# A change to a kernel

A Trainium2 kernel in raw Bass. Each change is traced through the code before it is run; then its result is given, and at the end why.

## The inputs

From the reference program:

~~~python
D_MODEL = 1024
BATCH = 1
SEQ = 128
DEPTH = 2
DEC_BATCH = 1
DEC_SEQ = 256
PAST_LEN = 128
GRID_W = 64
MOD_CHUNKS = 6
EPS = 1e-6
POOL_WIDTH = D_MODEL // 2
POOL_GROUPS = 4
POOL_GROUP_W = POOL_WIDTH // POOL_GROUPS
POOL_WINDOWS = (2, 4, 8, 16)
N_Q_HEADS = 8
N_KV_HEADS = 2
GQA_GROUP = N_Q_HEADS // N_KV_HEADS
HEAD_DIM = 64
ATTN_WIDTH = N_Q_HEADS * HEAD_DIM
KV_WIDTH = N_KV_HEADS * HEAD_DIM
WINDOW = 128
BLOCK = 128
ROPE_BASE = 10000.0
ATTN_SCALE = HEAD_DIM ** -0.5
SSD_HEADS = 16
SSD_HEADDIM = 64
SSD_INNER = SSD_HEADS * SSD_HEADDIM
SSD_GROUPS = 2
HEADS_PER_GROUP = SSD_HEADS // SSD_GROUPS
D_STATE = 128
CONV_W = 5
CHUNK = 128
CONV_CH = SSD_INNER + 2 * SSD_GROUPS * D_STATE
N_BRANCH = 3
D_FF = 4 * D_MODEL
IN_SIZES = (POOL_WIDTH, ATTN_WIDTH, KV_WIDTH, KV_WIDTH, SSD_INNER, CONV_CH, 2 * SSD_HEADS, N_BRANCH * D_MODEL)
IN_COLS = sum(IN_SIZES)
kernel_name = "hybrid_pool_swa_ssd_prefix_dit_step"
~~~

The reference program's inputs, by name, type and shape:

~~~text
x_prompt: float32 [1, 128, 1024]
x_sample: float32 [1, 256, 1024]
cache_k: float32 [1, 2, 128, 2, 64]
cache_v: float32 [1, 2, 128, 2, 64]
state_ssd: float32 [1, 2, 2, 16, 64, 128]
c: float32 [1, 1024]
c_ctx: float32 [1024]
w_mod: float32 [2, 1024, 6144]
b_mod: float32 [2, 6144]
norm1_g: float32 [2, 1024]
norm2_g: float32 [2, 1024]
w_in: float32 [2, 1024, 6944]
pool_w: float32 [2, 4, 128, 128]
pool_scale: float32 [2, 512]
w_pool_o: float32 [2, 512, 1024]
q_norm_g: float32 [2, 64]
k_norm_g: float32 [2, 64]
attn_sink: float32 [2, 8]
w_attn_o: float32 [2, 512, 1024]
conv_w: float32 [2, 5, 1536]
conv_b: float32 [2, 1536]
dt_bias: float32 [2, 2, 16]
a_log: float32 [2, 2, 16]
d_skip: float32 [2, 16]
ssd_norm_g: float32 [2, 1024]
w_ssd_o: float32 [2, 1024, 1024]
w_out: float32 [2, 1024, 1024]
w_mlp1: float32 [2, 1024, 4096]
w_mlp2: float32 [2, 4096, 1024]
~~~

## The kernel

This version passes the check below. Parts that the changes do not touch are left out, as marked.

~~~python
from contextlib import ExitStack
import numpy as np
import concourse.bass as bass
from concourse import mybir
F32 = mybir.dt.float32
F32R = mybir.dt.float32r
ALU = mybir.AluOpType
ACT = mybir.ActivationFunctionType
AX_X = mybir.AxisListType.X
P = 128
D = 1024
KT = D // P
DEPTH = 2
CTX = 128
LAT = 256
T = CTX + LAT
TT = T // P
# ... lines 18 to 26 left out
HG = 8
INNER = 1024
# ... lines 29 to 37 left out
CVW = CTX + 2 + LAT
PPW = 8 + CTX + 8 + LAT + 8
SEG = ((0, CTX), (CTX, T))
# ... lines 41 to 72 left out
ORDER = unit_order()
UNIT = {u: n for n, u in enumerate(ORDER)}
# ... lines 75 to 77 left out
STEP_ENDS, LOADS, SPLIT = [], [], []
# ... lines 79 to 85 left out
SPLIT_AT = {u: n for n, u in enumerate(SPLIT)}
# ... lines 87 to 127 left out
for _name, _n in (("ident", P), ("upper", P), ("lower", P), ("ones", P), ("mask1", P), ("mask2", P),
                  ("rope", 2 * 2 * HD), ("edge", 4 * 16), ("comb", 16), ("eps", 1), ("slot", 10), ("after", P)):
# ... lines 130 to 132 left out
def constants():
# ... lines 134 to 147 left out
    for t in range(2):
        pos = t * P + r
        for half, at in enumerate((pos // GRID_W, pos % GRID_W)):
# ... lines 151 to 156 left out
    for g, w in enumerate(WINDOWS):
# ... lines 158 to 163 left out
    put("eps", np.full((P, 1), EPS, np.float32))
# ... lines 165 to 169 left out
def backbone_step(nc, consts, x_prompt, x_sample, cache_k, cache_v, state_ssd, c, c_ctx, w_mod, b_mod, norm1_g,
# ... lines 171 to 193 left out
    with ExitStack() as ctx:
# ... lines 195 to 199 left out
        def sem(name):
            return ctx.enter_context(nc.semaphore(name))
# ... lines 202 to 216 left out
        xbuf = sb("xbuf", [P, TT, INNER])
# ... lines 218 to 224 left out
        tb = sb("tb", [P, 4, 392])
# ... lines 226 to 231 left out
        modcs = sb("modc", [P, DEPTH, 48, 2])
        coefs = sb("coef", [P, DEPTH, 2, KT, 2])
# ... lines 234 to 236 left out
        small = sb("small", [P, 112])
# ... lines 238 to 248 left out
        comb, eps = const("comb"), const("eps")
# ... lines 250 to 263 left out
        ew = arena_s[:, 0:2048].rearrange("p (b h i) -> p b h i", b=2, h=HG)
# ... lines 265 to 276 left out
        mtmp = tb[:, 2, 0:T]
# ... lines 278 to 282 left out
        adt_slots = tb[:].rearrange("p a b -> p (a b)")[:, 0:6 * P]
        acs_part = tb[:].rearrange("p a b -> p (a b)")[:, 0:6 * P]
        log_slots = tb[:].rearrange("p a b -> p (a b)")[:, 6 * P:12 * P]
        spread = blo_low[:].rearrange("p k t -> p (k t)")[:, 0:8 * P].rearrange("p (b h i) -> p b h i", b=2, h=4)
        ytmp = tb[:].rearrange("p a b -> p (a b)")[:, 0:512]
        def columns(l):
            pcol = pcols[:, l, :]
            return (pcol[:, 0:60].rearrange("p (w j) -> p w j", w=CONV_W), pcol[:, 60:72], pcol[:, 72:80], pcol[:, 80:88],
                    pcol[:, 88:92], pcol[:, 92:100], pcol[:, 100:148])
        qg, kg, sink = bcast[:, 0:64], bcast[:, 64:128], bcast[:, 128:136]
        dtb, alog, dskip = bcast[:, 136:168], bcast[:, 168:200], bcast[:, 200:216]
        (dtr, dtv, dta, dte, dtw, dtl, dtm, dtd, dtf, adt, acs, eac, etot, wdec) = [dts[:, i] for i in range(14)]
# ... lines 295 to 300 stand in the diff
        raw_loaded = [sem(f"raw_loaded{i}") for i in range(RAW)]
        hi_ready, lo_ready, gemm_step = sem("hi_ready"), sem("lo_ready"), sem("gemm_step")
        const_loaded, x_loaded, param_loaded, column_loaded = (sem("const_loaded"), sem("x_loaded"), sem("param_loaded"),
                                                               sem("column_loaded"))
# ... lines 305 to 310 left out
        t_ready, h_row, h_hi, h_ready, coef_ready = sem("t_ready"), sem("h_row"), sem("h_hi"), sem("h_ready"), sem("coef_ready")
# ... lines 312 to 334 left out
                                                            sem("ydiag_done"), sem("y_free"))
        state_loaded, state_staged, state_out = sem("state_loaded"), sem("state_staged"), sem("state_out")
        zs_ready, yz_ready, ysq_ready, yn_ready, ytrans, ssd_hi, ssd_ready = (sem("zs_ready"), sem("yz_ready"),
                          sem("ysq_ready"), sem("yn_ready"), sem("ytrans"), sem("ssd_hi"), sem("ssd_ready"))
# ... lines 339 to 345 stand in the diff
        kv_out, out_staged, out_stored, ytm_done = sem("kv_out"), sem("out_staged"), sem("out_stored"), sem("ytm_done")
        dve_link, pool_link, kvd_ready, act_free = sem("dve_link"), sem("pool_link"), sem("kvd_ready"), sem("act_free")
        block = ctx.enter_context(nc.Block())
        def step_end(l, name, i, m=None):
            u = UNIT[l, name, i]
            return STEP_ENDS[u] if m is None else STEP_ENDS[u] - STEPS_OF.get(name, 2) + m + 1
        def split_end(l, name, i):
            u = UNIT[l, name, i]
            return min(len([v for v in SPLIT if v <= u]) - 1 + WS, len([v for v in SPLIT if v <= u + RAW - 2]))
        def freed(tile):
            l, name, i = tile
            if name == "kvd":
# ... lines 358 to 382 left out
        def _(sp):
# ... lines 384 to 386 left out
            sp.dma_start(xbuf[:, 0, :], x_prompt.rearrange("b s d -> (b s) d")).then_inc(x_loaded, 16)
            sp.dma_start(xbuf[:, 1:3, :], x_sample.rearrange("b (t s) d -> s (b t) d", s=P)).then_inc(x_loaded, 16)
            def issue(l, name, i, src, width):
                u = UNIT[l, name, i]
# ... lines 391 to 429 left out
            for l in range(DEPTH):
# ... lines 431 to 435 left out
                for kq in range(4):
                    u = UNIT[l, "kvd", kq]
# ... lines 438 to 465 left out
                for r, (load, name, i) in enumerate(rounds):
# ... lines 467 to 472 left out
                for name, n in SSD_FILL:
                    for i in range(name == "gaa", n):
                        (gate_unit if name in GATES else out_unit)(name, i)
                        first_mod2("fill", fills.index((name, i)))
                    if name == "gaa":
# ... lines 478 to 484 stand in the diff
                for n in range(2):
                    for kq in range(4):
                        wide(l, "z", 4 * n + kq, w_in_r, l * D + kq * 256, C_Z + n * 512)
                for i in range(2, 4):
                    gate_unit("gsb", i)
# ... lines 490 to 511 left out
            for b in range(4):
                cols = slice(b * 256, b * 256 + 256)
                sp.wait_ge(out_staged, 2 * b + 2)
                sp.dma_start(y_prompt.rearrange("b s d -> (b s) d")[:, cols], xbuf[:, 0, cols]).then_inc(out_stored, 16)
                sp.dma_start(y_sample.rearrange("b (t s) d -> s (b t) d", s=P)[:, :, cols], xbuf[:, 1:3, cols])\
# ... lines 517 to 519 left out
        def _(pe):
# ... lines 521 to 523 left out
            for k in range(KT):
                if k >= 4:
                    pe.wait_ge(x_mlp, k - 3)
                for t in range(TT):
                    last = nc.tensor.transpose(bank[k % 4][:, tm_cols(t)], xbuf[:, t, tm_cols(k)], ident)
# ... lines 529 to 533 left out
            for l in range(DEPTH):
# ... lines 535 to 540 left out
                def halves(u):
                    pe.wait_ge(lo_ready, SPLIT_AT[u] + 1)
                    return whi[:, SPLIT_AT[u] % WS, :], wlo[u % RAW]
                def gemm_cm(name, i, hi, lo, k0, first, last, cols=T, between=None):
                    uh, ul = (w.rearrange("p (k n) -> p k n", k=4) for w in halves(UNIT[l, name, i]))
# ... lines 546 to 555 left out
                def gemm_tm(name, i, cols):
                    kq = i % 4
                    uh, ul = (w.rearrange("p (k n) -> p k n", k=2)[:, :, 0:cols] for w in halves(UNIT[l, name, i]))
# ... lines 559 to 567 left out
                def gemm_mod(of, name, i):
                    n, kq = i // 4, i % 4
                    u = UNIT[of, name, i]
# ... lines 571 to 593 left out
                def stats(of, norm, k_range):
                    summed = of or norm
                    for k in k_range:
# ... lines 597 to 600 left out
                        nc.tensor.matmul(ybank[:, 0:T], ones, sq_sum if summed and k < SUMMED else tb[:, k % 2, 0:T],
# ... lines 602 to 618 left out
                for kq in range(4):
                    pe.wait_ge(h_ready, l * 2 * KT + 2 * kq + 2)
                    gemm_tm("kvd", kq, KVD_COLS)
# ... lines 622 to 625 left out
                def x_transposes(j):
# ... lines 627 to 629 left out
                    src = tb[:, 2 + j % 2, 0:CVW] if j < 8 else bc_cm[:, j - 8, :]
                    for t, (a, b) in enumerate(CV):
# ... lines 632 to 764 left out
                for g in range(2):
# ... lines 766 to 784 left out
                    for t, (a, b) in enumerate(CV):
# ... lines 786 to 831 left out
                for i in range(2, 4):
                    gemm_cm("gsb", i, ahi, alo, 4 * (i % 2), i % 2 == 0, i % 2 == 1)
# ... lines 834 to 838 left out
                for k in range(KT):
                    if k >= 4:
                        pe.wait_ge(ssd_ready, l * KT + k - 3)
                    for t in range(TT):
                        ins = nc.tensor.transpose(spare[k % 4][:, tm_cols(t)], xbuf[:, t, tm_cols(k)], ident)
# ... lines 844 to 897 left out
        def _(act):
            act.wait_ge(const_loaded, 48)
            for n, name in enumerate(("ident", "mask1", "mask2")):
# ... lines 901 to 908 left out
            def weights_to(end):
                while split[0] < end:
                    n = split[0]
                    u = SPLIT[n]
                    act.wait_ge(raw_loaded[u % RAW], LOADS[u])
                    if n >= WS:
                        act.wait_ge(gemm_step, STEP_ENDS[SPLIT[n - WS]])
                    src, dst = raw[u % RAW], whi[:, n % WS, :]
                    if ORDER[u][1] == "kvd":
                        src, dst = (w.rearrange("p (k n) -> p k n", k=2)[:, :, 0:KVD_COLS] for w in (src, dst))
                    nc.scalar.copy(dst, src).then_inc(hi_ready, 1)
                    split[0] += 1
            for l in range(DEPTH):
                convw, convb, n1col, n2col, pscol, ssdcol, bmcol = columns(l)
                def ahead(name, i):
                    weights_to(split_end(l, name, i))
                def done(name, i, m=None, of=l):
                    act.wait_ge(gemm_step, step_end(of, name, i, m))
                def squares(of, norm, k):
# ... lines 928 to 931 left out
                    if k >= 2 and of == norm == 0:
                        act.wait_ge(sq_used, k - 1)
                    elif k >= 2:
                        act.wait_ge(sq_summed, (of * 2 + norm - 1) * (SUMMED - 1) + max(k - 2, 1))
# ... lines 936 to 950 stand in the diff
                        ins = nc.scalar.activation(ahi[k][:, a:b], xT[:, k, a:b], ACT.Copy, scale=coefs[:, l, 1, k, v:v + 1])
                    ins.then_inc(h_hi, 1)
                def mod_rows(of, part):
                    name = ("mod1", "mod2")[part]
# ... lines 955 to 964 left out
                def root(norm, dst):
                    act.wait_ge(sq_used, KT + (l * 2 + norm) * (KT + 1 - SUMMED))
                    nc.scalar.activation(dst, ybank[:, 0:T], ACT.Sqrt, bias=eps, scale=1.0 / D).then_inc(root_ready, 1)
# ... lines 968 to 973 left out
                root(0, tb[:, 0, 0:T])
                if l == 0:
                    mod_rows(0, 0)
                for kq in range(4):
                    weights_to(SPLIT_AT[UNIT[l, "kvd", kq]] + 1)
                    h_rows((2 * kq, 2 * kq + 1))
                ahead("kvd", 3)
                for t in range(TT):
                    done("kvd", 3, t)
                    src = bank[BANKS[l, "kvd", t][0]]
# ... lines 984 to 987 left out
                nc.scalar.activation(dte, dta, ACT.Exp, scale=-1.0).then_inc(dt_act, 1)
# ... lines 989 to 995 left out
                ahead("q", 3)
                for t in range(TT):
                    done("q", 3, t)
                    nc.scalar.activation(rtmp[:, t, 512:640], qk[:, t, 512:640], ACT.Square).then_inc(qksq_ready, 1)
                    nc.scalar.activation(rtmp[:, t, 0:512], bank[BANKS[l, "q", t][0]][:], ACT.Square).then_inc(qksq_ready, 1)
                    nc.scalar.copy(qk[:, t, 0:512], bank[BANKS[l, "q", t][0]][:]).then_inc(qkv_ready, 1)
                def conv_in(b):
                    ahead("xbc", 2 * b + 1)
# ... lines 1004 to 1011 left out
                def first_tap(b):
                    for j in (2 * b, 2 * b + 1):
# ... lines 1014 to 1018 left out
                        nc.scalar.activation(tb[:, 2 + j % 2, 0:CVW], cpad[:, j % 2, 0:CVW], ACT.Identity, bias=convb[:, j:j + 1],
                                             scale=convw[:, 0, j:j + 1]).then_inc(tap_ready, 1)
                def conv_out(b):
                    for j in (2 * b, 2 * b + 1):
                        act.wait_ge(conv_ready, l * 12 + j + 1)
                        dst = tb[:, 2 + j % 2, 0:CVW] if j < 8 else bc_cm[:, j - 8, :]
                        nc.scalar.activation(dst, tb[:, 2 + j % 2, 0:CVW], ACT.Silu).then_inc(silu_ready, 1)
                def x_copies(b):
                    for j in (2 * b, 2 * b + 1):
                        act.wait_ge(xtm_done, l * 10 + j + 1)
                        src = seg_ps[:, j % 2, 0:T].rearrange("p (t n) -> p t n", t=TT)
                        dst = xbuf[:, :, tm_cols(j)] if j < 8 else b_tm[:, :, tm_cols(j - 8)]
                        nc.scalar.copy(dst, src).then_inc(xtm_ready, 1)
                def pool_in(b):
                    ahead("pool", 2 * b + 1)
# ... lines 1034 to 1039 left out
                def kdup_rows():
                    act.wait_ge(qkrot_ready, l + 1)
                    act.wait_ge(param_loaded, (l + 1) * 9 * 16)
                    for n, src in enumerate((qk[:, 1, 512:640], qk[:, 2, 512:640], kvc[:, 0, :], qk[:, 0, 512:640])):
# ... lines 1044 to 1055 left out
                ahead("xbc", 0)
                act.wait_ge(qkss_ready, l + 1)
                nc.scalar.activation(rsq, ssq, ACT.Sqrt, bias=eps, scale=1.0 / HD).then_inc(qkroot_ready, 1)
# ... lines 1059 to 1070 left out
                def prob_exp(i):
# ... lines 1072 to 1075 left out
                    for h in range(2):
                        nc.scalar.activation(prob[:, h, 0:n], seg_ps[:, h, 0:n], ACT.Exp, bias=nbias[:, h:h + 1], scale=SCALE,
                                             accum_out=den[:, h:h + 1]).then_inc(probs_exp, 1)
# ... lines 1079 to 1084 left out
                def pool_round(g):
                    act.wait_ge(pmix_done, l * 4 + g + 1)
                    src = bank[BANKS[l, "pmix", g][0]]
                    nc.scalar.activation(bhi[g][:, :], src[:, 0:T], ACT.Copy, scale=pscol[:, g:g + 1]).then_inc(pmix_hi, 1)
                filler = [(name, i) for name, n in POOL_FILL + SSD_FILL for i in range(n)]
                filled = [0]
                def gate_rows(name, i):
                    for m in range(2):
# ... lines 1093 to 1097 left out
                        elif name == "gsb":
# ... lines 1099 to 1106 left out
                        nc.scalar.activation(dst, bank[BANKS[l, name, tile][0]][:, 0:T], ACT.Tanh, scale=0.5)\
                            .then_inc(gate_ready, 1)
                def fill(n=1, between=None):
                    for _ in range(n):
                        name, i = filler[filled[0]]
                        filled[0] += 1
                        ahead(name, i)
# ... lines 1114 to 1132 left out
                nc.scalar.activation(acs_part, acsT, ACT.Copy, scale=full_part).then_inc(acsT_ready, 1)
# ... lines 1134 to 1140 left out
                def seg_copy(g, t):
# ... lines 1142 to 1145 left out
                    nc.scalar.copy(ew[:, (g + t) % 2].rearrange("p h i -> p (h i)"), seg_ps[:].rearrange("p b n -> p (b n)"))\
                        .then_inc(seg_taken, 1)
                def seg_exp(g, t):
                    act.wait_ge(seg_taken, (l * 2 + g) * 6 + 2 * t + 2)
                    rows = ew[:, (g + t) % 2].rearrange("p h i -> p (h i)")
# ... lines 1151 to 1155 left out
                for g in range(2):
# ... lines 1157 to 1173 left out
                    keep(5, stage[:, 0, :], stT_ready, (l * 2 + g) * 2 + 1)
                    keep(6, stage[:, 1, :], state_staged, (l * 2 + g) * 2 + 1)
                    keep(7, stage[:, 0, :], stT_ready, (l * 2 + g) * 2 + 2)
                    seg_exp(g, 2)
# ... lines 1178 to 1185 stand in the diff
                        i = 3 * n + t
                        done("z", 4 * n + 3, t)
                        if i >= 2:
                            act.wait_ge(yz_ready, l * 6 + i - 1)
# ... lines 1190 to 1202 stand in the diff
                gate_rows("gsb", 3)
                for k in range(KT):
                    act.wait_ge(ytrans, l * KT + k + 1)
                    spare = (seg_ps[:, 0, :], seg_ps[:, 1, :], ybank, aux)[k % 4]
                    nc.scalar.activation(ahi[k][:, :], spare[:, 0:T], ACT.Copy, scale=ssdcol[:, k:k + 1]).then_inc(ssd_hi, 1)
                for b in range(4):
                    ahead("so", 2 * b + 1)
                    for m in range(2):
                        act.wait_ge(merged_full, l * KT + 2 * b + m + 1)
                        nc.scalar.activation(bhi[2 * b + m][:, :], merged[:, 2 * b + m, :], ACT.Copy, scale=0.5).then_inc(m_hi, 1)
                act.wait_ge(modc_ready, l * 2 + 2)
                nc.scalar.copy(ahi_all[:, :, T:T + 2], modcs[:, l, 24:32, :]).then_inc(shift_hi, 1)
                for b in range(4):
                    ahead("wo", 2 * b + 1)
# ... lines 1217 to 1219 left out
                ahead("mlp", 0)
                root(1, rstd2)
                def out_rows(k_range):
                    for k in k_range:
                        act.wait_ge(ytm_done, k + 1)
                        src = (seg_ps[:, 0, :], seg_ps[:, 1, :], ybank, aux)[k % 4]
                        nc.scalar.copy(xbuf[:, :, tm_cols(k)], src[:, 0:T].rearrange("p (t n) -> p t n", t=TT))\
                            .then_inc(out_staged, 1)
                for q in range(4):
                    for b in range(4):
                        if l + 1 < DEPTH and (q, b) == (1, 3):
                            mod_rows(l + 1, 0)
                        ahead("mlp", 16 * q + 2 * b + 1)
                        for m in range(2):
# ... lines 1234 to 1238 left out
                            row = tb[:, 2 + k % 2, 0:T]
                            for v, (c, d) in enumerate(SEG):
                                ins = nc.scalar.activation(row[:, c:d], tb[:, k % 2, c:d], ACT.Relu, bias=hbias[:, k % 2, v:v + 1])
                            ins.then_inc(relu_ready, 1)
                            act.wait_ge(relu_ready, n + 1)
                            nc.scalar.activation(bhi[k][:, :], row, ACT.Square).then_inc(hid_hi, 1)
                        if l + 1 < DEPTH and q == 0 and b == 2:
                            column_copy(l + 1)
                    for b in range(4):
                        ahead("mlp", 16 * q + 8 + 2 * b + 1)
# ... lines 1249 to 1256 left out
        def _(dve):
# ... lines 1258 to 1266 left out
            def weights_to(end):
                while split[0] < end:
                    n = split[0]
                    u = SPLIT[n]
                    dve.wait_ge(hi_ready, n + 1)
                    full, top, rest = raw[u % RAW], whi[:, n % WS, :], wlo[u % RAW]
                    if ORDER[u][1] == "kvd":
                        full, top, rest = (w.rearrange("p (k n) -> p k n", k=2)[:, :, 0:KVD_COLS] for w in (full, top, rest))
                    nc.vector.tensor_tensor(rest, full, top.bitcast(F32), ALU.subtract).then_inc(lo_ready, 1)
                    split[0] += 1
            for l in range(DEPTH):
                convw, convb, n1col, n2col, pscol, ssdcol, bmcol = columns(l)
                modc, coef = modcs[:, l], coefs[:, l]
                def ahead(name, i):
                    weights_to(split_end(l, name, i))
                def done(name, i, m=None):
                    dve.wait_ge(gemm_step, step_end(l, name, i, m))
                def norm_rows():
                    rstd = tb[:, 0, 0:T]
                    dve.wait_ge(root_ready, l * 2 + 1)
                    link(nc.vector.reciprocal(rstd, rstd))
                    def scaled(k):
                        nc.vector.tensor_tensor(tb[:, 1 + k % 3, 0:T], xT[:, k, :], rstd, ALU.mult).then_inc(t_ready, 1)
                    for k in range(3):
# ... lines 1291 to 1296 stand in the diff
                            .then_inc(h_ready, 1)
                        if k + 3 < KT:
                            dve.wait_ge(h_ready, l * 2 * KT + k + 1)
                            scaled(k + 3)
                        if k % 2:
                            weights_to(SPLIT_AT[UNIT[l, "kvd", k // 2]] + 1)
                def scaled_lo(k):
                    dve.wait_ge(h_hi, (l * 2 + 1) * KT + k + 1)
                    for v, (a, b) in enumerate(SEG):
                        ins = nc.vector.scalar_tensor_tensor(alo[k][:, a:b], xT[:, k, a:b], coef[:, 1, k, v:v + 1],
                                                             ahi[k][:, a:b].bitcast(F32), ALU.mult, ALU.subtract)
                    ins.then_inc(h_ready, 1)
                def modulation(of, part):
# ... lines 1310 to 1315 left out
                    nc.vector.tensor_tensor(modcs[:, of, a:b, :].rearrange("p (n j) v -> p n j v", j=4),
                                            aux[:, at:at + 8 * n].rearrange("p (j n v) -> p n j v", j=4, v=2),
                                            bm[:, a:b].rearrange("p (n j) -> p n j", j=4).unsqueeze(3)
                                            .to_broadcast([P, n, 4, 2]), ALU.add)\
# ... lines 1320 to 1323 left out
                    nc.vector.scalar_tensor_tensor(coefs[:, of, part], modcs[:, of, s:s + 8, :], 1.0,
                                                   gain.unsqueeze(2).to_broadcast([P, KT, 2]), ALU.add, ALU.mult)                        .then_inc(coef_ready, 1)
# ... lines 1326 to 1335 left out
                link(nc.vector.tensor_scalar(nsink, sink, -1.0, None, ALU.mult))
                ahead("kvd", 3)
                def conv(channels):
                    for j in channels:
                        dve.wait_ge(tap_ready, l * 12 + j + 1)
                        row, src = tb[:, 2 + j % 2, 0:CVW], cpad[:, j % 2, :]
                        for w in range(1, CONV_W):
                            ins = nc.vector.scalar_tensor_tensor(row, src[:, w:w + CVW], convw[:, w, j:j + 1], row, ALU.mult, ALU.add)
# ... lines 1344 to 1346 left out
                def qk_norm():
                    dve.wait_ge(qksq_ready, (l + 1) * 6)
                    heads = [P, TT, NQK, HD]
                    nc.vector.tensor_reduce(ssq, rtmp.rearrange("p t (h d) -> p t h d", d=HD), AX_X, ALU.add).then_inc(qkss_ready, 1)
                    ahead("xbc", 1)
# ... lines 1352 to 1354 left out
                    for t in range(TT):
                        link(nc.vector.tensor_tensor(qkh[:, t], qkh[:, t], rsq[:, 10 * t:10 * t + 10].unsqueeze(2)
                                                     .to_broadcast([P, NQK, HD]), ALU.mult))
                    for t in range(TT):
                        nc.vector.tensor_tensor(qkh[:, t, 0:8], qkh[:, t, 0:8], qg.unsqueeze(1).to_broadcast([P, 8, HD]), ALU.mult)
                        ins = nc.vector.tensor_tensor(qkh[:, t, 8:10], qkh[:, t, 8:10], kg.unsqueeze(1).to_broadcast([P, 2, HD]),
                                                      ALU.mult)
                    ins.then_inc(qkn_ready, 1)
                    dve.wait_ge(qkn_ready, l + 1)
                def qk_rope():
                    qkh = qk.rearrange("p t (h d) -> p t h d", d=HD)
                    rt = rtmp.rearrange("p t (h d) -> p t h d", d=HD)
                    for t in (1, 2):
# ... lines 1368 to 1370 left out
                        nc.vector.tensor_tensor(rt[:, 0], qkh[:, t], rope[:, t - 1, 0:1, :].to_broadcast([P, NQK, HD]), ALU.mult)
                        for j in range(2):
                            half = s[:, :, j, :].unsqueeze(1).to_broadcast([P, NQK, 2, 16])
                            ins = nc.vector.tensor_tensor(turned[:, :, j, :].rearrange("p (h a) i -> p h a i", a=2),
                                                          x[:, :, 1 - j, :].rearrange("p (h a) i -> p h a i", a=2), half, ALU.mult)
                        link(ins)
                        ins = nc.vector.tensor_tensor(qkh[:, t], rt[:, 0], rt[:, t], ALU.add)
# ... lines 1378 to 1380 left out
                def softplus():
# ... lines 1382 to 1384 left out
                    nc.vector.tensor_tensor(by_t(dtv), by_t(dtr), wide(dtb), ALU.add).then_inc(dt_step, 1)
                    dve.wait_ge(dt_step, l * 4 + 1)
                    nc.vector.scalar_tensor_tensor(dta, dtv, -1.0, dtv, ALU.mult, ALU.max).then_inc(dt_step, 1)
                    dve.wait_ge(dt_act, l * 4 + 1)
                    nc.vector.tensor_scalar(dtw, dte, 1.0, None, ALU.add).then_inc(dt_step, 1)
                    dve.wait_ge(dt_step, l * 4 + 3)
                    link(nc.vector.tensor_scalar(dtm, dtw, 1.0, None, ALU.is_equal))
                    link(nc.vector.scalar_tensor_tensor(dtd, dtw, -1.0, dtm, ALU.add, ALU.add))
                    link(nc.vector.reciprocal(dtd, dtd))
                    dve.wait_ge(dt_act, l * 4 + 3)
                    link(nc.vector.tensor_tensor(dtl, dtl, dtd, ALU.mult))
                    link(nc.vector.tensor_tensor(dtl, dtl, dtm, ALU.add))
                    link(nc.vector.tensor_tensor(dtl, dtl, dte, ALU.mult))
                    link(nc.vector.scalar_tensor_tensor(dta, dtv, 0.0, dtl, ALU.max, ALU.add))
                    link(nc.vector.scalar_tensor_tensor(by_t(adt), by_t(dta), -1.0, wide(dtf[:, 0:32]), ALU.mult, ALU.mult))
                    nc.vector.tensor_scalar(dtm, dta, 1.2e-38, None, ALU.max).then_inc(dt_step, 1)
                def slot_columns():
# ... lines 1402 to 1405 left out
                    nc.vector.tensor_scalar(log_slots.rearrange("p (i s h) -> p i s h", s=8, h=4)[:, :, 2:4, :], each(dtw, 2), -1.0,
                                            None, ALU.mult).then_inc(adt_ready, 1)
                softplus()
                ahead("q", 3)
                ahead("xbc", 0)
                qk_norm()
                ahead("pool", 0)
                conv((0, 1))
                ahead("pool", 1)
                qk_rope()
                ahead("xbc", 2)
                ahead("xbc", 3)
# ... lines 1418 to 1420 left out
                def head_max(i):
# ... lines 1422 to 1425 left out
                    nc.vector.scalar_tensor_tensor(nbias, nmax, SCALE, nsink[:, 2 * hp:2 * hp + 2], ALU.mult, ALU.min)\
                        .then_inc(nbias_ready, 1)
                    dve.wait_ge(nbias_ready, l * 12 + i + 1)
                    nc.vector.tensor_tensor(sadd, nbias, sink[:, 2 * hp:2 * hp + 2], ALU.add).then_inc(sadd_ready, 1)
                def head_norm(i):
                    n = P if PAIRS[i][0] == 0 else 3 * P
                    dve.wait_ge(sexp_ready, l * 12 + i + 1)
                    link(nc.vector.tensor_tensor(den, den, sexp, ALU.add))
                    link(nc.vector.reciprocal(rden, den))
                    for h in range(2):
                        ins = nc.vector.tensor_scalar(prob[:, h, 0:n], prob[:, h, 0:n], rden[:, h:h + 1], None, ALU.mult)
# ... lines 1437 to 1442 left out
                def pooled(g):
                    dve.wait_ge(pwin_ready, l * 4 + g + 1)
                    a, b = 8, 16 + T
                    nc.vector.scalar_tensor_tensor(pu[:, g, a:b], pwin[:, g % 2, a:b], 1.0 / WINDOWS[g], pu[:, g, a:b],
                                                   ALU.mult, ALU.subtract).then_inc(pooled_ready, 1)
                def pool_rest(g):
                    dve.wait_ge(pmix_hi, l * 4 + g + 1)
                    nc.vector.scalar_tensor_tensor(blo[g][:, :], bank[BANKS[l, "pmix", g][0]][:, 0:T], pscol[:, g:g + 1],
                                                   bhi[g][:, :].bitcast(F32), ALU.mult, ALU.subtract).then_inc(pmix_ready, 1)
                filler = [(name, i) for name, n in POOL_FILL + SSD_FILL for i in range(n)]
                filled = [0]
                def gated(k, at, tile, dst, gates):
                    dve.wait_ge(gate_ready, l * 24 + at + 1)
                    nc.vector.scalar_tensor_tensor(dst, gates, 1.0, bank[BANKS[tile][0]][:, 0:T], ALU.add, ALU.mult)\
                        .then_inc(gated_ready, 1)
                def fill(n=1):
                    for _ in range(n):
                        name, i = filler[filled[0]]
                        filled[0] += 1
                        ahead(name, i)
# ... lines 1463 to 1465 left out
                        for m in range(2):
# ... lines 1467 to 1470 left out
                            if attn:
                                dve.wait_ge(gated_ready, l * 24 + at + 1)
                                link(nc.vector.tensor_tensor(merged[:, k, :], merged[:, k, :], mtmp, ALU.add))
                for b in (2, 3, 4):
                    ahead("xbc", 2 * b + 1)
# ... lines 1476 to 1478 left out
                ahead("xbc", 11)
                conv((10, 11))
                ahead("pool", 3)
# ... lines 1482 to 1500 left out
                link(nc.vector.scalar_tensor_tensor(acs_row, acs_hi.bitcast(F32), hi_part, acs_part, ALU.mult, ALU.add))
                nc.vector.tensor_scalar(acs_hi, acs_row.bitcast(F32), keep_col, unit_col, ALU.mult, ALU.add).then_inc(rows_ready, 1)
                dve.wait_ge(rows_ready, l * 2 + 1)
                nc.vector.tensor_scalar(acs_row, acs_row.bitcast(F32), keep_row, unit_row, ALU.mult, ALU.add).then_inc(rows_ready, 1)
# ... lines 1505 to 1508 left out
                nc.vector.tensor_tensor(wdec, wdec, dta, ALU.mult).then_inc(wdec_ready, 1)
                def pick(g, t):
                    dve.wait_ge(seg_taken, (l * 2 + g) * 6 + 2 * t + 1)
                    dve.wait_ge(seg_done, (l * 2 + g) * 6 + 2 * t + 2)
                    nc.vector.copy_predicated(ew[:, (g + t) % 2], backward.unsqueeze(1).to_broadcast([P, HG, P]),
                                              seg_ps[:].rearrange("p b (h i) -> p (b h) i", i=P)).then_inc(seg_taken, 1)
                def weigh(g, t):
                    dve.wait_ge(exp_ready, (l * 2 + g) * 3 + t + 1)
                    rows = ew[:, (g + t) % 2]
                    nc.vector.tensor_tensor(rows, rows, cbs[:, t, :].unsqueeze(1).to_broadcast([P, HG, P]), ALU.mult)\
                        .then_inc(w_ready, 1)
                def skip_columns(g):
                    diag = tb[:, 3, 0:T].rearrange("p (t n) -> p t n", t=TT)
                    link(nc.vector.tensor_tensor(diag, cbs[:], ident.unsqueeze(1).to_broadcast([P, TT, P]), ALU.mult))
                    link(nc.vector.tensor_reduce(cb_diag[:], diag, AX_X, ALU.add))
                    back = dta.rearrange("p (t e h) -> p t e h", t=TT, e=2)[:, :, 1, g * 8:g * 8 + 8]
                    link(nc.vector.tensor_tensor(skips[:, g], back, cb_diag[:].unsqueeze(2).to_broadcast([P, TT, HG]), ALU.mult))
                    nc.vector.tensor_tensor(skips[:, g], skips[:, g], dskip[:, g * 8:g * 8 + 8].unsqueeze(1)
                                            .to_broadcast([P, TT, HG]), ALU.add).then_inc(skip_ready, 1)
# ... lines 1528 to 1532 left out
                def next_state(g, n, t, e, src, dst):
                    dve.wait_ge(st_ready, (l * 2 + g) * 2 + src + 1)
                    link(nc.vector.tensor_tensor(heads(st[:, dst, :]), heads(st[:, src, :]), per_head(etot, t, e, g), ALU.mult))
                    dve.wait_ge(aux_done, (l * 2 + g) * 13 + n + 1)
                    nc.vector.tensor_tensor(st[:, dst, :], st[:, dst, :], aux, ALU.add).then_inc(aux_free, 1)
                def y_diag(g, t):
# ... lines 1539 to 1542 left out
                    nc.vector.tensor_tensor(xbuf[:, t, cols], dtx[:, (g + t) % 2, :], ybank, ALU.add).then_inc(y_free, 1)
                    dve.wait_ge(y_free, (l * 2 + g) * 3 + t + 1)
                def y_off(g, n, t, e):
                    cols = slice(g * 512, g * 512 + 512)
                    dve.wait_ge(aux_done, (l * 2 + g) * 13 + n + 1)
                    nc.vector.tensor_tensor(heads(ytmp), heads(aux), per_head(eac, t, e, g), ALU.mult).then_inc(aux_free, 1)
                    dve.wait_ge(aux_free, (l * 2 + g) * 13 + n + 1)
                    link(nc.vector.tensor_tensor(xbuf[:, t, cols], xbuf[:, t, cols], ytmp, ALU.add))
# ... lines 1551 to 1582 left out
                for n in range(2):
                    ahead("z", 4 * n + 3)
                    for t in range(TT):
                        cols = slice(n * 512, n * 512 + 512)
                        dve.wait_ge(zs_ready, l * 6 + 3 * n + t + 1)
                        nc.vector.tensor_tensor(xbuf[:, t, cols], xbuf[:, t, cols], dtx[:, (3 * n + t) % 2, :], ALU.mult)\
                            .then_inc(yz_ready, 1)
# ... lines 1590 to 1595 stand in the diff
                    nc.vector.tensor_scalar(xbuf[:, t, :], xbuf[:, t, :], yrs[:, t:t + 1], None, ALU.mult).then_inc(yn_ready, 1)
                ahead("gsb", 3)
                for k in range(KT):
                    dve.wait_ge(ssd_hi, l * KT + k + 1)
                    spare = (seg_ps[:, 0, :], seg_ps[:, 1, :], ybank, aux)[k % 4]
                    nc.vector.scalar_tensor_tensor(alo[k][:, :], spare[:, 0:T], ssdcol[:, k:k + 1], ahi[k][:, :].bitcast(F32),
                                                   ALU.mult, ALU.subtract).then_inc(ssd_ready, 1)
                for b in range(4):
                    ahead("so", 2 * b + 1)
                    for m in range(2):
# ... lines 1606 to 1609 left out
                        nc.vector.tensor_tensor(merged[:, k, :], merged[:, k, :], mtmp, ALU.add).then_inc(merged_full, 1)
                        dve.wait_ge(m_hi, l * KT + k + 1)
                        nc.vector.scalar_tensor_tensor(blo[k][:, :], merged[:, k, :], 0.5, bhi[k][:, :].bitcast(F32), ALU.mult,
                                                       ALU.subtract).then_inc(m_ready, 1)
                def add_to_x(k, gain, psum, signal):
                    for v, (a, b) in enumerate(SEG):
                        ins = nc.vector.scalar_tensor_tensor(xT[:, k, a:b], psum[:, a:b], modc[:, gain + k, v:v + 1], xT[:, k, a:b],
                                                             ALU.mult, ALU.add)
                    ins.then_inc(signal, 1)
                for b in range(4):
                    ahead("wo", 2 * b + 1)
# ... lines 1621 to 1624 left out
                    if b == 0:
                        dve.wait_ge(shift_hi, l + 1)
                        nc.vector.tensor_tensor(alo_all[:, :, T:T + 2], modc[:, 24:32, :], ahi_all[:, :, T:T + 2].bitcast(F32),
# ... lines 1628 to 1631 left out
                ahead("mlp", 0)
                dve.wait_ge(root_ready, l * 2 + 2)
                link(nc.vector.reciprocal(rstd2, rstd2))
                for q in range(4):
                    for b in range(4):
                        ahead("mlp", 16 * q + 2 * b + 1)
                        n = (l * 4 + q) * KT + 2 * b
                        for m in range(2):
# ... lines 1640 to 1644 left out
                            nc.vector.tensor_tensor(tb[:, m, 0:T], psum[:, 0:T], rstd2, ALU.mult).then_inc(scaled_ready, 1)
                        for m in range(2):
                            k = 2 * b + m
                            row = tb[:, 2 + m, 0:T]
                            dve.wait_ge(relu_ready, n + m + 1)
                            nc.vector.tensor_tensor(tb[:, m, 0:T], row, row, ALU.mult).then_inc(hid_sq, 1)
                            dve.wait_ge(hid_sq, n + m + 1)
                            dve.wait_ge(hid_hi, n + m + 1)
                            nc.vector.tensor_tensor(blo[k][:, :], tb[:, m, 0:T], bhi[k][:, :].bitcast(F32), ALU.subtract)\
                                .then_inc(hid_ready, 1)
                    for b in range(4):
                        if l + 1 < DEPTH and (q, b) == (1, 2):
                            modulation(l + 1, 0)
                        ahead("mlp", 16 * q + 8 + 2 * b + 1)
# ... lines 1659 to 1663 left out
        def _(pool):
# ... lines 1665 to 1669 left out
            def square_sum(of, norm):
                for n in range(1, SUMMED):
# ... lines 1672 to 1674 left out
                    nc.gpsimd.tensor_tensor(sq_sum, tb[:, 0, 0:T] if n == 1 else sq_sum, tb[:, n % 2, 0:T], ALU.add)\
                        .then_inc(sq_summed, 1)
            for l in range(DEPTH):
                for g in range(4):
# ... lines 1679 to 1682 left out
                    link(nc.gpsimd.tensor_tensor(pwin[:, 0, 1:PPW], u[:, 0:PPW - 1], u[:, 1:PPW], ALU.add))
                    lo, hi, shift = 1, PPW, 1
                    for level in range(1, g + 1):
                        lo, hi = lo + shift, hi - shift
                        a, b = pwin[:, (level - 1) % 2, :], pwin[:, level % 2, :]
                        link(nc.gpsimd.tensor_tensor(b[:, lo:hi], a[:, lo - shift:hi - shift], a[:, lo + shift:hi + shift], ALU.add))
                        shift *= 2
                    s = pwin[:, g % 2, :]
                    for a, b in ((8, 8 + CTX), (16 + CTX, 16 + T)):
                        ends = s[:, a:b].rearrange("p (e i) -> p e i", i=8)[:, ::(b - a) // 8 - 1, :]
                        ins = nc.gpsimd.tensor_tensor(ends, ends, edge[:, g], ALU.mult)
                    ins.then_inc(pwin_ready, 1)
                def spread_rows(g, i):
                    if i >= 2 or g:
                        pool.wait_ge(seg_done, (l * 2 + g) * 6 + i - 1)
                    nc.gpsimd.tensor_tensor(spread[:, i % 2], acs_col[:, i, :].bitcast(F32).unsqueeze(1).to_broadcast([P, 4, P]),
                                            own_head.unsqueeze(2).to_broadcast([P, 4, P]), ALU.mult).then_inc(spread_ready, 1)
# ... lines 1700 to 1703 left out
                def weighted(dst, values, g, t):
                    return nc.gpsimd.tensor_tensor(dst.rearrange("p (h d) -> p h d", d=HD),
                                                   xbuf[:, t, g * 512:g * 512 + 512].rearrange("p (h d) -> p h d", d=HD),
                                                   values.unsqueeze(2).to_broadcast([P, HG, HD]), ALU.mult)
# ... lines 1708 to 1741 left out
def kernel(**inputs):
# ... lines 1743 to 1751 left out
    for i, shape in enumerate(_OUTS):
# ... lines 1753 to 1756 left out
~~~

## The check

Each version is built for the chip and then run in the instruction-level simulator with its race detector on. The run must end, and the outputs must be finite and agree with the reference within bounds. A version can fail by a data race, a semaphore race, a deadlock, NaN or inf, wrong values, a read of memory that it has not written, or a refusal by the build. The simulator fills memory that was never written with NaN and refuses most reads of bytes that still belong to an earlier tile. The race detector takes semaphore waits and drains, with what follows from them, as order. Queue order serves between TensorE's matmuls and transposes, except in the row-tile case below; on another engine it does not order a compute instruction's write after an earlier compute instruction's read, whatever the distance. It also counts as data races, when nothing orders them, two engines on one PSUM bank and 32-partition quadrant, reads included; two matmuls from different row tiles of one tiling mode into one bank and quadrant; and two Pool instructions in which different Q7 cores both read or both write the same 16 partitions, the cores being counted from each operand's start partition. A wait on an engine's compute instruction covers its earlier compute instructions. Most reads of SBUF or PSUM bytes last written under another tensor's name are refused, padding included.

## Change 1, to the kernel above

~~~diff
--- before.py
+++ after.py
@@ -295,6 +295,8 @@
         nsink, nmax, nbias, sadd, sexp = (small[:, 0:8], small[:, 8:10], small[:, 10:12], small[:, 12:14],
                                           small[:, 14:16])
         den, rden, ysum, yrs = small[:, 16:18], small[:, 18:20], small[:, 20:23], small[:, 24:27]
+        yhalf = small[:, 100:106]
+        root_table = small[:, 106:107]
         ssq = small[:, 32:62]
         rsq = small[:, 64:94]
         hbias = small[:, 96:100].rearrange("p (n v) -> p n v", v=2)
@@ -339,7 +341,8 @@
         gate_ready, gated_ready, merged_step, merged_full, m_hi, m_ready = (sem("gate_ready"), sem("gated_ready"),
                           sem("merged_step"), sem("merged_full"), sem("m_hi"), sem("m_ready"))
         scaled_ready, relu_ready, hid_hi, hid_ready = sem("scaled_ready"), sem("relu_ready"), sem("hid_hi"), sem("hid_ready")
-        shift_hi = sem("shift_hi")
+        ysum_ready = sem("ysum_ready")
+        shift_hi, first_row = sem("shift_hi"), sem("first_row")
         root_ready, qkss_ready, qkroot_ready, yroot_ready = (sem("root_ready"), sem("qkss_ready"), sem("qkroot_ready"),
                                                              sem("yroot_ready"))
         hid_sq, kdup_ready, pwin_ready, tap_ready = sem("hid_sq"), sem("kdup_ready"), sem("pwin_ready"), sem("tap_ready")
@@ -478,7 +481,7 @@
                         sp.wait_ge(pmix_done, l * 4 + 4)
                         sp.wait_ge(conv_ready, l * 12 + 12)
                         load_states(0)
-                    if name == ("gab", "aob")[l]:
+                    if name == "aob":
                         store_states(0)
                         sp.wait_ge(state_out, (l * 2 + 1) * 32)
                         load_states(1)
@@ -936,15 +939,17 @@
                     nc.scalar.activation(tb[:, k % 2, 0:T], xT[:, k, :], ACT.Square).then_inc(sq_ready, 1)
                 def h_rows(k_range):
                     for k in k_range:
-                        if k == 0:
+                        row = tb[:, 1 + k % 3, 0:T]
+                        if k < 2:
+                            act.wait_ge(first_row, l * 2 + k + 1)
+                        else:
                             act.wait_ge(coef_ready, l * 2 + 1)
-                        act.wait_ge(t_ready, l * KT + k + 1)
-                        row = tb[:, 1 + k % 3, 0:T]
-                        for v, (a, b) in enumerate(SEG):
-                            ins = nc.scalar.activation(row[:, a:b], row[:, a:b], ACT.Identity, bias=modcs[:, l, k, v:v + 1],
-                                                       scale=coefs[:, l, 0, k, v:v + 1])
-                        ins.then_inc(h_row, 1)
-                        act.wait_ge(h_row, l * KT + k + 1)
+                            act.wait_ge(t_ready, l * KT + k + 1)
+                            for v, (a, b) in enumerate(SEG):
+                                ins = nc.scalar.activation(row[:, a:b], row[:, a:b], ACT.Identity, bias=modcs[:, l, k, v:v + 1],
+                                                           scale=coefs[:, l, 0, k, v:v + 1])
+                            ins.then_inc(h_row, 1)
+                            act.wait_ge(h_row, l * (KT - 2) + k - 1)
                         nc.scalar.copy(ahi[k][:, :], row).then_inc(h_hi, 1)
                 def scaled_hi(k):
                     for v, (a, b) in enumerate(SEG):
@@ -1178,8 +1183,19 @@
                     fill(slot[5])
                     keep(8, stage[:, 2, :], state_staged, (l * 2 + g) * 2 + 2)
                     fill(slot[8] + slot[6] + slot[7])
+                def z_squares(n):
+                    for t in range(TT):
+                        i = 3 * n + t
+                        act.wait_ge(yz_ready, l * 6 + i + 1)
+                        if i >= 4:
+                            act.wait_ge(ysq_ready, l * 6 + i - 3)
+                        nc.scalar.activation(ew[:, i % 4 // 2, 4 * (i % 2):4 * (i % 2) + 4].rearrange("p h i -> p (h i)"),
+                                             xbuf[:, t, n * 512:n * 512 + 512], ACT.Square, accum_out=yhalf[:, i:i + 1])\
+                            .then_inc(ysq_ready, 1)
                 for n in range(2):
                     ahead("z", 4 * n + 3)
+                    if n:
+                        z_squares(0)
                     if l == 0 and n == 0:
                         mod_rows(0, 1)
                     for t in range(TT):
@@ -1190,13 +1206,9 @@
                         else:
                             act.wait_ge(y_free, (l + 1) * 6)
                         nc.scalar.activation(dtx[:, i % 2, :], bank[BANKS[l, "z", i][0]][:], ACT.Silu).then_inc(zs_ready, 1)
-                for t in range(TT):
-                    if t == 2:
-                        act.wait_ge(ysq_ready, l * TT + 1)
-                    act.wait_ge(yz_ready, l * 6 + 4 + t)
-                    nc.scalar.activation(ew[:, t % 2].rearrange("p h i -> p (h i)"), xbuf[:, t, :], ACT.Square,
-                                         accum_out=ysum[:, t:t + 1]).then_inc(ysq_ready, 1)
-                act.wait_ge(ysq_ready, (l + 1) * TT)
+                nc.scalar.activation(root_table, eps, ACT.Sqrt)
+                z_squares(1)
+                act.wait_ge(ysum_ready, l + 1)
                 nc.scalar.activation(yrs, ysum, ACT.Sqrt, bias=eps, scale=1.0 / INNER).then_inc(yroot_ready, 1)
                 ahead("gsb", 2)
                 ahead("gsb", 3)
@@ -1291,6 +1303,14 @@
                         scaled(k)
                     if l == 0:
                         modulation(0, 0)
+                    for k in range(2):
+                        dve.wait_ge(t_ready, l * KT + k + 1)
+                        row = tb[:, 1 + k % 3, 0:T]
+                        for v, (a, b) in enumerate(SEG):
+                            ins = nc.vector.tensor_scalar(row[:, a:b], row[:, a:b], coef[:, 0, k, v:v + 1], modc[:, k, v:v + 1],
+                                                          ALU.mult, ALU.add)
+                        ins.then_inc(first_row, 1)
+                    weights_to(SPLIT_AT[UNIT[l, "kvd", 0]] + 1)
                     for k in range(KT):
                         dve.wait_ge(h_hi, l * 2 * KT + k + 1)
                         nc.vector.tensor_tensor(alo[k][:, :], tb[:, 1 + k % 3, 0:T], ahi[k][:, :].bitcast(F32), ALU.subtract)\
@@ -1590,6 +1610,8 @@
                     if l == 0 and n == 0:
                         modulation(0, 1)
                 ahead("gsb", 2)
+                dve.wait_ge(ysq_ready, (l + 1) * 6)
+                nc.vector.tensor_tensor(ysum, yhalf[:, 0:3], yhalf[:, 3:6], ALU.add).then_inc(ysum_ready, 1)
                 dve.wait_ge(yroot_ready, l + 1)
                 link(nc.vector.reciprocal(yrs, yrs))
                 for t in range(TT):
~~~

### Trace

1. The hunks, in order.
- Hunk 1 adds `yhalf = small[:, 100:106]` and `root_table = small[:, 106:107]`.
- Hunk 2 adds the semaphores `ysum_ready` and `first_row`.
- Hunk 3 (SP) moves `store_states(0)` and `load_states(1)` of layer 0 from after "gab" to after "aob".
- Hunk 4 (ScalarE `h_rows`): k = 0, 1 only wait on `first_row` and copy; `h_row` now counts 6 per layer.
- Hunk 5 (ScalarE) adds `z_squares`: writes quarters of `ew` and `yhalf`, reads `xbuf`; `ysq_ready` counts 6 per layer.
- Hunk 6 (ScalarE) removes the old squares with their `ysq_ready` and `yz_ready` waits, adds a Sqrt into `root_table`, and waits on `ysum_ready`.
- Hunk 7 (VectorE `norm_rows`) applies scale and shift to `tb` rows 1 and 2, reading `coef` and `modc`, and adds a `weights_to`.
- Hunk 8 (VectorE) sums the `yhalf` halves into `ysum`.

2. Hunk 1. `small` is `[P, 112]` and `hbias` ends at column 100, so columns 100 to 106 are in bounds and overlap no printed view. No allocation grows.

3. Hunk 7, writers of the new reads in layer 0. The order on VectorE is `scaled(0)`, `scaled(1)`, `scaled(2)`, then `modulation(0, 0)`, then the new loop. The last printed instruction of `modulation` writes `coefs[:, of, part]` and ends in `.then_inc(coef_ready, 1)`. With of = 0, part = 0 these bytes are `coefs[:, 0, 0]`. The new `tensor_scalar` reads `coef[:, 0, k, v:v + 1]`, with `coef = coefs[:, l]`: the same bytes, as a per-partition scalar.

4. Does anything order that read after the write? The only wait in the new loop is `dve.wait_ge(t_ready, l * KT + k + 1)`. For l = 0, k = 0 the value is 1, reached when `scaled(0)` completes. For k = 1 it is 2, from `scaled(1)`. Both precede `modulation(0, 0)` in the queue, and a wait covers the instruction waited on and earlier ones, not later ones. The passing code ordered this read with `act.wait_ge(coef_ready, l * 2 + 1)` on ScalarE at k = 0; the new VectorE loop has no wait on `coef_ready`. The Trainium skill's "VectorE: DVE Perf Modes" states that the drain after an op is no visibility fence, and that a `[P,1]` value written by one VectorE op and used as the next op's scalar, without a semaphore, was read stale in every trial. Lines 1326 to 1335, which may hold the tail of `modulation`, are left out. On the printed lines the first `tensor_scalar` (k = 0, columns 0:128) reads `coefs[:, 0, 0, 0, 0:1]` with no semaphore after its writer: a data race, whatever the schedule. The `modc` read depends on the earlier `modcs` write, whose signal stands in left-out lines 1320 to 1323.

5. Hunk 7 in layer 1. `coefs[:, 1, 0]` is written by `modulation(l + 1, 0)` at (q, b) = (1, 2) of layer 0. Later VectorE instructions increment `hid_sq` and VectorE itself runs `dve.wait_ge(hid_sq, n + m + 1)` in q = 2; `link(nc.vector.reciprocal(rstd, rstd))` follows too. Those waits cover the write, so the gap is confined to layer 0. The rows themselves are covered: `t_ready` at 9 and 10 are `scaled(0)` and `scaled(1)` of layer 1. Both pointer scalars are SBUF columns from `sb(...)`, whose default type is left out.

6. Hunk 4, counts. `first_row` gains 2 per layer: ScalarE waits for 1, 2, then 3, 4. `h_row`: k = 2, l = 0 waits for `0 + 2 - 1 = 1`; k = 7 waits for 6; l = 1, k = 2 waits for 7; the last is 12. Each equals the increment just made. `h_hi` still gains one per k. The dropped `coef_ready` wait at k < 2 leaves ScalarE with only a copy of `row`, which `first_row` orders after the second segment and so the first. Row 1 is rewritten by `scaled(3)` after `dve.wait_ge(h_hi, ...)` at 1 and `h_ready` at 1, which cover ScalarE's copy.

7. The added `weights_to` for kvd 0 on VectorE. It waits on `hi_ready`, which ScalarE raises in its own `weights_to(SPLIT_AT[UNIT[l, "kvd", kq]] + 1)` before `h_rows((0, 1))`. That copy waits for loads and older GEMM steps, not for `first_row`; and `first_row` is raised before VectorE blocks. No cycle forms, and the later call at k = 1 finds `split[0]` already advanced.

8. `z_squares`, slots. i = 0 to 5 write `ew[:, 0, 0:4]`, `ew[:, 0, 4:8]`, `ew[:, 1, 0:4]`, `ew[:, 1, 4:8]`, then `ew[:, 0, 0:4]` and `ew[:, 0, 4:8]` again, each 4 × 128 = 512 wide like the `xbuf` half. i = 4 waits `ysq_ready` for `l * 6 + 1` (square 0) and i = 5 for `l * 6 + 2` (square 1): the right writers. The `xbuf` read waits for `yz_ready` at `l * 6 + i + 1`, the multiply of that same (n, t). The squares of half 0 and VectorE's multiplies of columns 512:1024 touch disjoint columns of `xbuf`. Earlier VectorE use of `ew` precedes the `yz_ready` increment in its queue. TensorE's reads of `ew` are in left-out lines; the Silu before it waits `y_free` at `(l + 1) * 6`.

9. Can `z_squares(0)` block? It needs `yz_ready` up to 3. VectorE needs `zs_ready` 1 to 3, raised in n = 0, and its `ahead("z", 3)` needs `hi_ready`, raised earlier on ScalarE. `mod_rows(0, 1)` stays in n = 0. All three increments arrive.

10. Hunk 8 and the root. `ysq_ready` at 6, then 12, covers all six `yhalf` columns; column t plus column t + 3 is the sum over all 1024 channels of tile t, as before. ScalarE's Sqrt waits for `ysum_ready` at l + 1. VectorE's preceding `ahead("gsb", 2)` needs `hi_ready`, while ScalarE's matching call comes after `ysum_ready`: is that a cycle? In the passing code VectorE's `dve.wait_ge(yroot_ready, l + 1)` also followed it but ScalarE's root did not depend on it; now it does. Both engines compute `split_end` alike, and if `split_end(l, "gsb", 2)` exceeds `split_end(l, "z", 7)`, VectorE waits for a copy that ScalarE issues only after `ysum_ready`. `split_end` grows with the unit index, and the SP order puts "gsb" 2 directly after "z" 7, so a deadlock here is likely. `WS`, `RAW` and `SPLIT` are left out, so the numbers cannot be formed.

11. `root_table` is written once per layer and never read; `act.wait_ge(relu_ready, n + 1)` lies between the two writes. `eps` is covered by `const_loaded`. The final scaling of `xbuf` follows `ysq_ready` at 6. Hunk 3 makes layer 0 match layer 1's placement; the bodies of `store_states` and `load_states` are left out, so it is not decided here.

12. Weighing. The unordered `coefs` read of step 4 occurs in the first norm of layer 0 on every schedule. The probable cycle of step 10 lies late in layer 0, after the SSD branch, and is met second. The forecast is a data race on `coefs[:, 0, 0]`, with a deadlock next in rank should left-out lines order that read.

Verdict before the run: it fails with a data race (chance of passing: 6 in 100).

### Result

The version deadlocked.

~~~text
DeadlockException: Deadlock detected!
simulate(): machine quiescent with 19 timeline(s) still parked — deadlock:
  core 0 I-10536: parked on SemWait { wait: SyncWait { sync_type: semaphore, id: 208, ant_name: Some("ysum_ready"), wait_mode: sem_ge_imm, wait_value: Some(1), wait_reg: None }, receive_overhead_ns: 8 }
  core 0 I-13114: parked on SemWait { wait: SyncWait { sync_type: semaphore, id: 108, ant_name: Some("hi_ready"), wait_mode: sem_ge_imm, wait_value: Some(66), wait_reg: None }, receive_overhead_ns: 7 }
  core 0 I-15333: parked on SemWait { wait: SyncWait { sync_type: semaphore, id: 123, ant_name: Some("sq_ready"), wait_mode: sem_ge_imm, wait_value: Some(10), wait_reg: None }, receive_overhead_ns: 35 }
[cut]
~~~

## Trying a fix

Step 10 found it: ScalarE is parked on `ysum_ready` at 1, and VectorE, by its `ahead("gsb", 2)`, likely on `hi_ready` at 66. The sum must precede that call. The `sq_ready` wait at 10 likely follows; the message is cut. Step 4's missing `coef_ready` wait is supplied too.

~~~diff
--- before.py
+++ after.py
@@ -1304,4 +1304,5 @@
                     if l == 0:
                         modulation(0, 0)
+                    dve.wait_ge(coef_ready, l * 2 + 1)
                     for k in range(2):
                         dve.wait_ge(t_ready, l * KT + k + 1)
@@ -1610,7 +1611,7 @@
                     if l == 0 and n == 0:
                         modulation(0, 1)
-                ahead("gsb", 2)
                 dve.wait_ge(ysq_ready, (l + 1) * 6)
                 nc.vector.tensor_tensor(ysum, yhalf[:, 0:3], yhalf[:, 3:6], ALU.add).then_inc(ysum_ready, 1)
+                ahead("gsb", 2)
                 dve.wait_ge(yroot_ready, l + 1)
                 link(nc.vector.reciprocal(yrs, yrs))
~~~

The six squares do not need the copy that `ahead("gsb", 2)` waits for, so VectorE can raise `ysum_ready` before it waits for that copy, and ScalarE then reaches its own `ahead("gsb", 2)`. The `coef_ready` values 1 and 3 are those ScalarE already uses, and their increments precede the wait in VectorE's queue. The remaining risk is a race hidden by the stop: the moved state traffic or TensorE's left-out reads of `ew`. A pass is more likely than not. Chance of passing: 85 in 100.

The patched version passed the check.

The pass confirms that summing before `ahead("gsb", 2)` cures the deadlock; the patched version was not run on a chip. Both parts of the patch ran together, so the run does not show that the `coef_ready` wait was needed. That wait rests on a guess at left-out lines, likely adds order that already stood there, and holds VectorE only for its own coefficients. The change keeps all its parts.

## Why change 1 failed

An engine's wait blocks all its later instructions, so two waits whose increments each stand behind the other never end; the rule comes from the code. Before the change ScalarE's root waited only on `yz_ready`, raised ahead of VectorE's `ahead("gsb", 2)`, and on its own `ysq_ready`. A chip would hang too (not run): the Trainium skill's "Debugging Trainium Hangs" lists unsatisfiable semaphore waits as a cause.

The trace in hindsight. Step 10 found the cycle ("a deadlock here is likely"), but step 12 ranked it second. The wrong claim is in step 4: "a data race, whatever the schedule". The step had itself noted that the tail of `modulation` may be left out, and a VectorE wait on `coef_ready` may stand there. The failing version passed through that read before it deadlocked, and the printed part of its report shows no race. The patched version adds the wait, so its pass does not decide the point. The finding was possible, not certain. Step 5's "the gap is confined to layer 0" and step 12's "on every schedule" take the same gap as given.

Step 10 stopped at "the numbers cannot be formed". The printed code went further. "gsb" 2 goes through `halves`, so it is in `SPLIT`, and the first term of `split_end` rises past its value for "z" 7; only the `RAW` term stays open. ScalarE's printed lines make no `weights_to` call between `ahead("z", 7)` and the `ysum_ready` wait. The waits of the cycle were printed, which ranks it higher. The counts of steps 5, 6 and 8 recount correctly.

To carry over. When a change makes engine A wait on a new signal from engine B, list every wait that B passes before that increment, helper calls such as `ahead` included, and check that none needs an increment that A issues after its new wait. Rank a cycle whose waits are all printed above a missing wait that may stand in left-out lines.
